# A change to a kernel

A Trainium2 kernel in raw Bass. Each change is traced through the code before it is run; then its result is given, and at the end why.

## The inputs

From the reference program:

~~~python
D_MODEL = 1024
BATCH = 1
SEQ = 512
DEPTH = 1
CONV_WIDTH = 512
CONV_KERNEL = 31
N_HEADS = 8
HEAD_K = 64
HEAD_V = 64
KEY_DIM = N_HEADS * HEAD_K
VAL_DIM = N_HEADS * HEAD_V
SHORT_CONV = 4
CHUNK = 64
N_GROUPS = 4
EXPERTS_PER_GROUP = 8
N_EXPERTS = N_GROUPS * EXPERTS_PER_GROUP
TOP_K = 2
D_EXPERT = 256
EPS = 1e-6
IN_SPLITS = (2 * CONV_WIDTH, KEY_DIM, KEY_DIM, VAL_DIM, VAL_DIM, N_HEADS, N_HEADS, D_MODEL, D_MODEL)
D_IN = 2 * CONV_WIDTH + 2 * KEY_DIM + 2 * VAL_DIM + 2 * N_HEADS + 2 * D_MODEL
kernel_name = 'hybrid_conformer_gdn_hiermoe'
_drawn_inputs = setup_inputs
def setup_inputs(seed: int = 0) -> dict:
    key = jax.random.key(seed)
    ks = jax.random.split(key, 24)
    L = DEPTH
    def nrm(k, shape, scale):
        return jax.random.normal(k, shape, dtype=jnp.float32) * scale
    def gain(k, shape):
        return 1.0 + 0.01 * jax.random.normal(k, shape, dtype=jnp.float32)
    dt = jnp.exp(jax.random.uniform(ks[12], (L, N_HEADS), minval=np.log(1e-3), maxval=np.log(1e-1)))
    return {
        'x': nrm(ks[0], (BATCH, SEQ, D_MODEL), 1.0),
        'norm_mix_gain': gain(ks[1], (L, D_MODEL)),
        'w_in': nrm(ks[2], (L, D_MODEL, D_IN), D_MODEL ** -0.5),
        'conv_dw_w': nrm(ks[3], (L, CONV_KERNEL, CONV_WIDTH), CONV_KERNEL ** -0.5),
        'conv_dw_b': nrm(ks[4], (L, CONV_WIDTH), 0.01),
        'conv_ln_gain': gain(ks[5], (L, CONV_WIDTH)),
        'conv_ln_bias': nrm(ks[6], (L, CONV_WIDTH), 0.01),
        'w_conv_out': nrm(ks[7], (L, CONV_WIDTH, D_MODEL), CONV_WIDTH ** -0.5),
        'gdn_conv_w': nrm(ks[8], (L, SHORT_CONV, 2 * KEY_DIM + VAL_DIM), SHORT_CONV ** -0.5),
        'gdn_a_log': jnp.log(jax.random.uniform(ks[9], (L, N_HEADS), minval=1.0, maxval=16.0)),
        'gdn_dt_bias': jnp.log(jnp.expm1(dt)),
        'gdn_norm_gain': gain(ks[10], (L, HEAD_V)),
        'w_gdn_out': nrm(ks[11], (L, VAL_DIM, D_MODEL), VAL_DIM ** -0.5),
        'w_out': nrm(ks[13], (L, D_MODEL, D_MODEL), D_MODEL ** -0.5),
        'norm_ffn_gain': gain(ks[14], (L, D_MODEL)),
        'w_router_group': nrm(ks[15], (L, D_MODEL, N_GROUPS), D_MODEL ** -0.5),
        'b_router_group': nrm(ks[16], (L, N_GROUPS), 0.01),
        'w_router_expert': nrm(ks[17], (L, D_MODEL, N_EXPERTS), D_MODEL ** -0.5),
        'b_router_expert': nrm(ks[18], (L, N_EXPERTS), 0.01),
        'w_expert_gate': nrm(ks[19], (L, N_EXPERTS, D_MODEL, D_EXPERT), D_MODEL ** -0.5),
        'w_expert_up': nrm(ks[20], (L, N_EXPERTS, D_MODEL, D_EXPERT), D_MODEL ** -0.5),
        'w_expert_down': nrm(ks[21], (L, N_EXPERTS, D_EXPERT, D_MODEL), D_EXPERT ** -0.5),
        'final_norm_gain': gain(ks[22], (D_MODEL,)),
    }
def setup_inputs(seed=0):
    import zlib
    import numpy as np
    out = dict(_drawn_inputs(seed))
    spreads = {}
    factors = {'norm_mix_gain': 3.958,
     'conv_dw_b': 3.702,
     'conv_ln_gain': 5.928,
     'conv_ln_bias': 6.505,
     'gdn_norm_gain': 3.866,
     'norm_ffn_gain': 3.301,
     'b_router_group': 5.264,
     'b_router_expert': 3.43,
     'final_norm_gain': 5.655}
    for name, (base, spread) in spreads.items():
        noise = np.random.default_rng([zlib.crc32(name.encode()), seed]).standard_normal(out[name].shape)
        drawn = base * np.exp(spread * noise) if base else spread * noise
        out[name] = __import__('jax').numpy.asarray(drawn.astype(out[name].dtype))
    for name, factor in factors.items():
        out[name] = (out[name] * factor).astype(out[name].dtype)
    return out
~~~

## The kernel

This version passes the check below. Parts that the changes do not touch are left out, as marked.

~~~python
from contextlib import ExitStack
import concourse.bass as bass
from concourse import mybir
F32 = mybir.dt.float32
FR = mybir.dt.float32r
I32 = mybir.dt.int32
ACT = mybir.ActivationFunctionType
ALU = mybir.AluOpType
AX = mybir.AxisListType
P = 128
EPS = 1e-6
NEG = -1e30
# ... lines 13 to 19 left out
    def tell(self, ins, name, by=1):
        ins.then_inc(self[name], by)
        self.count[name] = self.count.get(name, 0) + by
        return self.count[name]
def hybrid_layer(nc, a, out, h2_rows, y_rows, h2T_keep, CAP):
    _, T, D = a["x"].shape
    KT = D // P
    NT = T // P
    CW = a["w_conv_out"].shape[1]
    TAPS = a["conv_dw_w"].shape[1]
# ... lines 30 to 32 left out
    DK = VD // H
    NP = H // 2
    ST = a["gdn_conv_w"].shape[1]
    NG = a["w_router_group"].shape[2]
# ... lines 37 to 40 left out
    HALF = 512
    NH2 = D // HALF
    WSLOT = KT * HALF
# ... lines 44 to 59 left out
    NR = NG + NE
# ... lines 61 to 66 left out
    with ExitStack() as ctx:
        S = Signals(nc, ctx)
        tell = S.tell
        def wait(eng, name, n):
            if not isinstance(n, int) or n > 0:
                eng.wait_ge(S[name], n)
# ... lines 73 to 91 left out
        R_HT = take(KT * T)
        R_RING = take(3 * WSLOT)
# ... lines 94 to 102 left out
        R_UP = take(CF * (T + TAPS - 1))
        R_ACC = take(CF * T)
        R_TMP = take(4 * T)
        def parts(name, off, *shape, dt=FR):
# ... lines 107 to 109 left out
            with ExitStack() as below:
                if off > 0:
                    below.enter_context(nc.sbuf_tensor(f"{name}_below", [P, off], F32))
# ... lines 113 to 138 left out
        x1 = at(R_HT, NT, D)
# ... lines 140 to 171 left out
        ident = at(take(P), P)
# ... lines 173 to 187 left out
        g1 = at(take(KT), KT)
# ... lines 189 to 198 left out
        epsb = at(take(1), 1)
# ... lines 200 to 203 left out
        sm = {n: at(take(NT), NT) for n in ("ss1", "r1", "ss2", "r2", "ss3", "r3", "gm", "gs", "gp", "m1", "m2", "w1",
                                            "w2", "tt", "p1", "p2", "s1", "s2", "v1", "v2", "ix", "mx")}
# ... lines 206 to 209 left out
        wd = [at(o + 2 * EPART, JE, D) for o in slot_at]
        assert slot_at[-1] + ESLOT <= R_ZG and EPART == JE * D
        R_Y = R_ZG
        ysb = [at(R_Y + i * D, D) for i in range(2)]
# ... lines 214 to 219 stand in the diff
        wr_wide = [at(R_S2 + 2 * D + k * NR, NL) for k in range(KT)]
        o2 = R_S2 + 2 * D + KT * NR + NL - NR
        assert o2 + D <= R_RING + 3 * WSLOT
        R_HE = (R_UP + 3 * D, R_MASK)
# ... lines 224 to 228 left out
        h2T = at(R_RING + WSLOT, KT, T)
        h2T_all = at(slot_at[5], KT, T)
        h2 = at(R_UP, NT, D)
        rt = R_TMP
        NRT = NT * NE
        def rte(i):
            return at(rt + i * NRT, NT, NE)
        lg = at(rt + 10 * NRT, NT, NR)
# ... lines 237 to 252 left out
        ohg = at(rt + 10 * NRT + NT * NR, NT, NG)
        dg = at(rt + 10 * NRT + NT * NR + NT * NG, NT, NG)
        rbias = at(rt + 10 * NRT + NT * NR + 2 * NT * NG, NR)
        descg = at(rt + 10 * NRT + NT * NR + 2 * NT * NG + NR, NT, NG)
        ovf = at(rt + 10 * NRT + NT * NR + 3 * NT * NG + NR, 2)
        e0 = rt + 10 * NRT + NT * NR + 3 * NT * NG + NR + 2
# ... lines 259 to 264 left out
        KH = KT // 2
# ... lines 266 to 270 left out
        bank = [ctx.enter_context(nc.psum_tensor(f"bank{i}", [P, 512], F32))[:, :] for i in range(8)]
        steps = list(range(NFIX)) + [EXTRA] + list(range(NFIX, NE))
        NSTEP = len(steps)
        step_of = {s: i for i, s in enumerate(steps)}
# ... lines 275 to 304 left out
        def bc(ap, shape):
            return ap.to_broadcast(shape)
# ... lines 307 to 310 left out
        jobs = {}
# ... lines 312 to 354 left out
        def _(pe):
            used = [None] * 8
            order = list(range(8))
            held = []
            def begin(name, freed_by, b=None):
                if b is None:
                    b = next(i for i in order if i not in held)
                order.remove(b)
                order.append(b)
                if used[b] is not None:
                    wait(pe, *used[b])
                used[b] = freed_by
                jobs[name] = [b, None, None]
                return bank[b]
            def end(ins, name, fam):
                n = tell(ins, fam)
                jobs[name][1:] = [fam, n]
# ... lines 372 to 641 left out
            def scan_gate():
                half, m = halves.pop(0)
# ... lines 644 to 650 left out
            for c in range(NT):
                cs = slice(c * P, (c + 1) * P)
                if c > 0:
                    b = begin(("KS", c), ("st_ready", 2 * c - 1))
# ... lines 655 to 657 left out
                    end(ins, ("KS", c), "scan_mm")
                    b = begin(("QS", c), ("st_ready", 2 * c))
                    for p in range(NP):
                        ins = pe.matmul(b[:, p * P:(p + 1) * P], qT[:, p, cs], Sst[:, p, :], start=True, stop=True)
                    end(ins, ("QS", c), "QS_mm")
                scan_gate()
                b = begin(("VN", c), ("vn_ready", c + 1))
# ... lines 665 to 671 left out
                end(ins, ("VN", c), "scan_mm")
                scan_gate()
                wait(pe, "vn_ready", c + 1)
                if c < NT - 1:
                    b = begin(("DS", c), ("S_ready", 2 * c + 2))
# ... lines 677 to 680 left out
                    end(ins, ("DS", c), "scan_mm")
                b = begin(("OV", c), ("ov_read", c + 1))
# ... lines 683 to 686 left out
                end(ins, ("OV", c), "OV_mm")
# ... lines 688 to 694 left out
            for m in range(KT):
                b = begin(("yc", m), ("yc_ready", m + 1))
# ... lines 697 to 700 left out
                end(ins, ("yc", m), "yc_mm")
# ... lines 702 to 706 left out
            for m in range(KT):
                b = begin(("yd", m), ("yc_ready", KT + m + 1))
                wait(pe, "b_lo", KT + m + 1)
                for f in range(NP):
# ... lines 711 to 743 stand in the diff
                    for m in range(KT):
                        if c == 0:
                            wait(pe, "w_lo_v", NPC + 4 * p + m // 2 + 1)
                        if c == 0 and p == 0:
                            wait(pe, "br_lo", CF + m + 1)
# ... lines 749 to 763 stand in the diff
            pe.matmul(b[:, 0:NT * NE], triu_s, hot, start=True, stop=False)
            for d in range(1, NT):
                ins = pe.matmul(b[:, d * NE:NT * NE], ones, hot[:, 0:(NT - d) * NE], start=False, stop=(d == NT - 1))
            end(ins, "rank", "route_mm")
            b = begin("count", ("keys", 1), 5)
# ... lines 769 to 772 left out
            end(ins, "count", "route_mm")
            b = begin("rows", ("perm_ready", 3), 4)
# ... lines 775 to 780 left out
            end(ins, "rows", "route_mm")
            b = begin("order", ("sorted", 2), 5)
# ... lines 783 to 785 left out
            end(ins, "order", "route_mm")
            b = begin("rows_e", ("perm_ready", 5), 6)
            wait(pe, "perm_ready", 3)
            for q in range(2):
                ins = pe.transpose(b[0:NE, q * CAP:(q + 1) * CAP], rows_r[0:CAP, q, :], ident[0:CAP, 0:CAP])
            end(ins, "rows_e", "route_mm")
            b = begin("sorted", ("sorted", 8), 7)
# ... lines 793 to 802 left out
            end(ins, "sorted", "route_mm")
            for b in range(5):
                wait(pe, *used[b])
            def ex_tr(g):
# ... lines 807 to 809 left out
                for k in range(KT):
                    ins = pe.transpose(bank[k // KH][:, (k % KH) * n:(k % KH + 1) * n],
                                       hs[g % NHS][0:n, :].rearrange("p (q k) -> p k q", k=KT)[:, k, :], ident[0:n, 0:n])
                ins.then_inc(S["ex_tr"], 1)
            def ex_gu(i):
# ... lines 815 to 819 left out
                o = bank[2 + i % 2]
# ... lines 821 to 883 left out
            with pe.If(fv > 0):
# ... lines 885 to 890 left out
                wait(pe, "h2T_ready", 2 * NT - 1 + KT)
                with pe.Fori(0, NE) as e:
# ... lines 893 to 900 left out
                    for c in range(NT):
                        for hf in range(NH2):
                            if c == 0 and hf == 0:
                                pe.wait_ge(S["ov_hid"], e * JE + JE + 1)
                            pe.wait_ge(S["ov_acc"], e * 2 * NT + c * NH2 + hf + 1)
# ... lines 906 to 910 left out
        def ready(eng, name):
            b, fam, n = jobs[name]
            wait(eng, fam, n)
            return bank[b]
        @block.sync
        def _(sp):
# ... lines 917 to 919 left out
            sp.dma_start(g1, a["norm_mix_gain"][0].rearrange("(p k) -> p k", k=KT)).then_inc(S["ld_small"], 16)
# ... lines 921 to 936 left out
            for i, n in enumerate(("conv_dw_b", "conv_ln_gain", "conv_ln_bias")):
# ... lines 938 to 941 left out
            zeros = list(range(NZ))
# ... lines 943 to 965 left out
            wait(sp, *jobs[("VN", NT - 1)][1:])
# ... lines 967 to 972 left out
            for c in range(NT):
                sp.dma_start(x1[:, c, :], xv[c]).then_inc(S[f"ld_x{c}"], 16)
# ... lines 975 to 983 left out
                sp.dma_start(wd[j], wde[e]).then_inc(S[f"ld_d{j}"], 16)
            fixed = {e: HOME.index(e) for e in range(NFIX)}
            expert_dn(fixed[2], 2)
            expert_gu(fixed[3], 3, (0,))
# ... lines 988 to 995 stand in the diff
            expert_dn(fixed[3], 3)
            expert_gu(fixed[5], 5, (1,))
            expert_dn(fixed[5], 5)
            for c in range(NT - 1):
                wait(sp, "h2_ready", c + 1)
                sp.dma_start(h2_rows[c * P:(c + 1) * P, :], h2[:, c, :]).then_inc(S["st_h2"], 16)
            wait(sp, "wo_mm", 2 * NT)
            expert_gu(fixed[5], 5, (0,))
            expert_gu(fixed[2], 2)
            wait(sp, "h2_ready", NT + 1)
            sp.dma_start(h2_rows[(NT - 1) * P:NT * P, :], h2[:, NT - 1, :]).then_inc(S["st_h2"], 16)
# ... lines 1007 to 1013 stand in the diff
            expert_dn(fixed[1], 1)
            wait(sp, "sorted", 1)
            for s in steps[NFIX:]:
                o = 0 if s == EXTRA else col_of[s]
# ... lines 1018 to 1024 left out
            sp.dma_start(gain3, a["final_norm_gain"].partition_broadcast(P)).then_inc(S["ld_part2"], 16)
# ... lines 1026 to 1042 left out
            for c in range(NT):
                wait(sp, "out_ready", c + 1)
                sp.dma_start(ov[c], x1[:, c, :]).then_inc(S["st_out"], 16)
            wait(sp, "st_out", 16 * NT)
        @block.gpsimd
        def _(gp):
# ... lines 1049 to 1060 left out
            sel(ident, ones, [[1, P]], 0, -1, ALU.is_equal).then_inc(S["consts"], 1)
# ... lines 1062 to 1138 left out
            gp.dma_start(rbias[:, 0:NG], a["b_router_group"][0].partition_broadcast(P)).then_inc(S["ld_rbias"], 16)
            gp.dma_start(rbias[:, NG:NR], a["b_router_expert"][0].partition_broadcast(P)).then_inc(S["ld_rbias"], 16)
            gp.memset(at(o2 - (NL - NR), NL - NR), 0.0).then_inc(S["rconst"], 1)
            gp.iota(desc, [[0, NT], [-1, NE]], NE, 0, allow_small_or_imprecise_dtypes=True).then_inc(S["rconst"], 1)
            gp.iota(descg, [[0, NT], [-1, NG]], NG, 0, allow_small_or_imprecise_dtypes=True).then_inc(S["rconst"], 1)
            gp.iota(rank_row, [[1, CAP]], 0, 0, allow_small_or_imprecise_dtypes=True).then_inc(S["rconst"], 1)
            gp.iota(code_c[:, 0, :, :], [[0, 2], [P, NT]], 1, 1, allow_small_or_imprecise_dtypes=True)\
                .then_inc(S["rconst"], 1)
            gp.iota(code_c[:, 1, :, :], [[T, 2], [P, NT]], 1, 1, allow_small_or_imprecise_dtypes=True)\
                .then_inc(S["rconst"], 1)
# ... lines 1149 to 1151 left out
            sel(half_col, half_col, [[0, 1]], -HP, 1, fill=-2.0).then_inc(S["rconst"], 1)
            gp.iota(e_col, [[0, 1]], 0, 1, allow_small_or_imprecise_dtypes=True).then_inc(S["rconst"], 1)
            link(gp.iota(tie_row, [[-1, NE]], NE - 1, 0, allow_small_or_imprecise_dtypes=True))
            gp.iota(tie_row[:, 0:NFIX], [[-1, NFIX]], first, 0, allow_small_or_imprecise_dtypes=True)\
                .then_inc(S["rconst"], 1)
# ... lines 1157 to 1160 left out
            gp.tensor_tensor(tie_col, tie_col, rank, ALU.add).then_inc(S["rconst"], 1)
# ... lines 1162 to 1201 left out
        def _(act):
            def copy(dst, src, fam, **kw):
                return tell(act.activation(dst, src, ACT.Copy, **kw), fam)
            for c in range(NT):
                act.wait_ge(S[f"ld_x{c}"], 16)
                act.activation(at(R_QK + c * D, D), xs[:, c, :], ACT.Square,
                               accum_out=sm["ss1"][:, c:c + 1]).then_inc(S["ss"], 1)
                act.wait_ge(S["ss"], c + 1)
                if c == 0:
                    act.wait_ge(S["eps_ready"], 1)
                act.activation(sm["ss1"][:, c:c + 1], sm["ss1"][:, c:c + 1], ACT.Sqrt, scale=1.0 / D,
                               bias=epsb).then_inc(S["norms"], 1)
# ... lines 1214 to 1216 left out
            def hi_part(s):
                wait(act, *arrived[s // NPC])
                if slot_user(s) is not None:
                    wait(act, *jobs[("w", slot_user(s))])
                act.activation(as_raw(w_hi[pslot(s)], s), raw(s), ACT.Copy).then_inc(S["w_hi"], 1)
            act.wait_ge(S["ld_small"], 96)
            act.activation(ab_hi, wab, ACT.Copy).then_inc(S["h_hi"], 1)
# ... lines 1224 to 1226 left out
            def softplus():
# ... lines 1228 to 1232 left out
                act.activation(sp_a, sp_a, ACT.Exp, scale=-1.0).then_inc(S["sp"], 1)
                act.wait_ge(S["sp"], 3)
                act.activation(sp_a, sp_a, ACT.Ln, bias=1.0).then_inc(S["sp"], 1)
# ... lines 1236 to 1240 left out
            def squares(n):
# ... lines 1242 to 1244 left out
                act.activation(sq[n % 2], (kT, qT)[n // NP][:, n % NP, :], ACT.Square).then_inc(S["sq_ready"], 1)
            def head_norms(n):
                act.wait_ge(S["ss_mm"], NP * n + NP)
                src = bank[jobs["ss"][0]][:, n * SC:(n + 1) * SC]
                dst, scale, bias = ((nk, 1.0, epsb), (nq, float(DK), epsb64))[n]
# ... lines 1250 to 1290 left out
            def gbc(h):
                if h >= GRP:
                    wait(act, "G_mm", h - GRP + 1)
                for c in range(NT):
                    act.activation(gb[h % GRP][:, c, :], tril_s, ACT.Copy, scale=gt[:, c, h:h + 1]).then_inc(S["gb_ready"], 1)
# ... lines 1296 to 1381 left out
            def square(i):
# ... lines 1383 to 1385 left out
                act.activation(lsq[i % 2], acc[:, i, :], ACT.Square).then_inc(S["lsq_ready"], 1)
# ... lines 1387 to 1417 left out
            def branch_hi(i):
# ... lines 1419 to 1421 left out
                act.activation(b_hi[i % 2], branch_raw(i), ACT.Copy).then_inc(S["b_hi"], 1)
            for c in range(NT):
                gate_c(2 * c)
                if c == NT - 1:
                    wait(act, *jobs[("KS", NT - 1)][1:])
# ... lines 1427 to 1431 left out
                act.activation(o_s, o_t, ACT.Square).then_inc(S["osq"], 1)
                act.wait_ge(S["oss"], c + 1)
                act.activation(ors[:, c, :], oss[:, c, :], ACT.Sqrt, scale=1.0 / DK, bias=epsb).then_inc(S["osq"], 1)
                if c < 2:
                    for i in (2 * c, 2 * c + 1):
                        act.wait_ge(S["xc_ready"], CF + i + 1)
                        o = i * (TAPS + 3)
                        act.activation(acc[:, i, :], acc[:, i, :], ACT.Silu, scale=par[:, o + TAPS + 1:o + TAPS + 2],
                                       bias=par[:, o + TAPS + 2:o + TAPS + 3]).then_inc(S["u_ready"], 1)
                        act.wait_ge(S["u_ready"], i + 1)
                        act.activation(u_hi[:, i, :], acc[:, i, :], ACT.Copy).then_inc(S["br_hi"], 1)
                gate_c(2 * c + 1)
            def wo_high(hf, q):
                wait(act, *arrived[cidx[f"wo{hf}"]])
                ks = slice(2 * q, 2 * q + 2)
                act.activation(wo_hi[hf][q // 2][:, 2 * (q % 2):2 * (q % 2) + 2, :],
                               at(place[cidx[f"wo{hf}"]], KT, HALF)[:, ks, :], ACT.Copy).then_inc(S["w_hi"], 1)
            def y_high(m):
                act.wait_ge(S["y_ready"], m + 1)
                act.activation(y_hi[2 * m // KT][:, m % (KT // 2), :], yT[:, m, :], ACT.Copy).then_inc(S["br_hi"], 1)
# ... lines 1452 to 1454 left out
            act.activation(o_hi.rearrange("p f (c n) -> p f c n", c=NT), oT, ACT.Copy).then_inc(S["br_hi"], 1)
# ... lines 1456 to 1472 left out
            y_high(KT - 1)
            wait(act, "yd_mm", KT)
            for q in range(4):
                wo_high(0, q)
# ... lines 1477 to 1498 stand in the diff
            act.activation(sm["tt"], sm["tt"], ACT.Exp).then_inc(S["route_exp"], 1)
            def heT_copy(g):
                wait(act, "ex_tr", g + 1)
                if g in ring_of and ring_of[g] >= 2:
# ... lines 1503 to 1505 left out
                for half in range(2):
                    ins = act.activation(dst[:, half * KH:(half + 1) * KH, :],
                                         bank[half][:, 0:KH * n].rearrange("p (k n) -> p k n", k=KH), ACT.Copy)
                ins.then_inc(S["heT"], 1)
            def ex_silu(i):
                wait(act, "ex_gu", i + 1)
                wait(act, "ex_hid", i)
                o, n = bank[2 + i % 2], rows_of(steps[i])
# ... lines 1514 to 1518 left out
            def hidT_copy(i):
# ... lines 1520 to 1523 left out
                act.activation(dst, bank[4][:, 0:JE * rows_of(s)].rearrange("p (m n) -> p m n", m=JE), ACT.Copy)\
                    .then_inc(S["hidT"], 1)
            def ex_y(i):
                wait(act, f"st_y{i % 2}", 16 * (i // 2))
                n = rows_of(steps[i])
                if steps[i] in BROAD:
                    for hf in range(NH2):
                        wait(act, "ex_d", outs(i - 1) + hf + 1)
                        act.activation(ysb[i % 2][0:n, hf * HALF:(hf + 1) * HALF], bank[6 + hf][0:n, :], ACT.Copy)\
                            .then_inc(S["ex_y"], 1)
                else:
                    wait(act, "ex_d", outs(i))
                    act.activation(ysb[i % 2][:, 0:HALF], bank[6 + i % 2][:], ACT.Copy).then_inc(S["ex_y"], 1)
# ... lines 1537 to 1539 left out
            for i, s in enumerate(steps):
# ... lines 1541 to 1550 left out
            with act.If(fv > 0):
                for k in range(KT):
                    act.wait_ge(S["h2T_again"], k + 1)
                    act.activation(h2T_all[:, k, :], bank[k][:], ACT.Copy).then_inc(S["h2T_ready"], 1)
                with act.Fori(0, NE) as e:
                    for m in range(JE):
                        act.wait_ge(S["ex_gu"], 2 * (e * JE + m) + NSTEP + 1)
                        act.wait_ge(S["ov_hid"], e * JE + m + 1)
                        act.activation(osil, bank[0][:], ACT.Silu).then_inc(S["ex_sil"], 1)
# ... lines 1560 to 1568 stand in the diff
        def _(v):
            n_chain = [0]
            def link(ins):
                n_chain[0] += 1
                ins.then_inc(S["dve_chain"], 1)
                v.wait_ge(S["dve_chain"], n_chain[0])
            TT, TS, STT = v.tensor_tensor, v.tensor_scalar, v.scalar_tensor_tensor
            link(v.memset(epsb, EPS))
            v.memset(epsb64, EPS * DK).then_inc(S["eps_ready"], 1)
            for c in range(NT):
                v.wait_ge(S["norms"], c + 1)
                link(v.reciprocal(sm["r1"][:, c:c + 1], sm["ss1"][:, c:c + 1]))
                TS(xs[:, c, :], xs[:, c, :], sm["r1"][:, c:c + 1], None, ALU.mult).then_inc(S["xs_ready"], 1)
            v.wait_ge(S["ld_small"], 96)
            for k in range(KT):
                src = ready(v, ("hT", k))
                v.wait_ge(S["h_hi"], k + 1)
                tell(STT(out=h_lo[:, k, :], in0=src[:], scalar=g1[:, k:k + 1], in1=h_hi[:, k, :].bitcast(F32),
# ... lines 1587 to 1597 left out
            def dw(n):
                for _ in range(n):
# ... lines 1600 to 1603 left out
                    prev = bank[dw_bank[i % 2]][:]
                    into = prev if t < TAPS - 1 else acc[:, i, :]
                    if t == 0:
                        if i >= 2:
                            v.wait_ge(S["dw_done"], i - 1)
                        ins = TS(into, upad[:, i, 0:T], par[:, o:o + 1], par[:, o + TAPS:o + TAPS + 1], ALU.mult,
                                 ALU.add)
                    else:
                        v.wait_ge(S["dw_step"], n_tap[0] - 1 if t < TAPS - 1 else n_tap[0])
                        ins = STT(out=into, in0=upad[:, i, t:t + T], scalar=par[:, o + t:o + t + 1],
                                  in1=prev, op0=ALU.mult, op1=ALU.add)
# ... lines 1615 to 1656 left out
            TT(gt, sp_b, bc(alog.unsqueeze(1), [P, NT, H]), ALU.mult).then_inc(S["y_sp"], 1)
# ... lines 1658 to 1687 left out
            def decayed(h):
                kk = ready(v, ("KK", h))
# ... lines 1690 to 1781 left out
            for c in range(NT):
# ... lines 1783 to 1797 left out
                if c < NT - 1:
# ... lines 1799 to 1801 left out
                    for r in range(2):
                        rs = slice(DK * r, DK * r + DK)
                        dst = Sst[rs, :, DK * r:DK * r + DK]
                        if c > 0:
                            link(TT(dst, dst, bc(gls[rs, c, :].unsqueeze(2), [DK, NP, DK]), ALU.mult))
                            tell(TT(dst, dst, src[rs, :, DK * r:DK * r + DK], ALU.add), "S_ready")
# ... lines 1808 to 1811 left out
                if c > 0:
                    v.wait_ge(S["st_ready"], 2 * c)
                    tell(TT(o_t, o_t, src[:], ALU.add), "ov_read")
# ... lines 1815 to 1823 left out
                v.tensor_reduce(oss[:, c, :], heads(o_s), AX.X, ALU.add).then_inc(S["oss"], 1)
                if c > 0:
                    gated(c - 1)
            def wo_low(hf, q):
                v.wait_ge(S["w_hi"], LAST_PIECE + 1 + 4 * (1 - hf) + q + 1)
                ks = slice(2 * q, 2 * q + 2)
                half = slice(2 * (q % 2), 2 * (q % 2) + 2)
                TT(wo_lo[hf][q // 2][:, half, :], at(place[cidx[f"wo{hf}"]], KT, HALF)[:, ks, :],
                   wo_hi[hf][q // 2][:, half, :].bitcast(F32), ALU.subtract)\
# ... lines 1833 to 1851 left out
            for m_ in range(KT):
                src = ready(v, ("yd", m_))
                tell(TT(sig[1][:, m_, :], sig[1][:, m_, :], src[:], ALU.mult), "yc_ready")
                v.wait_ge(S["yc_ready"], KT + m_ + 1)
                TT(yT[:, m_, :], yT[:, m_, :], sig[1][:, m_, :], ALU.add).then_inc(S["y_ready"], 1)
                if m_ > 0:
                    y_low(m_ - 1)
# ... lines 1859 to 1865 stand in the diff
                xx = x1[:, c, hf * HALF:(hf + 1) * HALF]
                tell(TT(xx, xx, src[:], ALU.add), "x1_ready")
# ... lines 1868 to 1889 stand in the diff
            def first_max(dst, x, n, dsc, mx):
                link(v.tensor_reduce(sm[mx], x, AX.X, ALU.max))
                link(TT(dst, x, col(mx, n), ALU.is_equal))
                link(TT(dst, dst, dsc, ALU.mult))
                link(v.tensor_reduce(sm["ix"], dst, AX.X, ALU.max))
                link(TT(dst, dst, col("ix", n), ALU.is_equal))
            glog, elog = lg[:, :, 0:NG], lg[:, :, NG:NR]
            first_max(ohg, glog, NG, descg, "gm")
            TT(dg, glog, col("gm", NG), ALU.subtract).then_inc(S["route_dif"], 1)
            link(TS(ohg, ohg, -NEG, NEG, ALU.mult, ALU.add))
            link(TT(le.rearrange("p c (g e) -> p c g e", g=NG), elog.rearrange("p c (g e) -> p c g e", g=NG),
                    bc(ohg.unsqueeze(3), [P, NT, NG, EG]), ALU.add))
            first_max(oh1, le, NE, desc, "m1")
            link(STT(out=rtmp, in0=oh1, scalar=4 * NEG, in1=le, op0=ALU.mult, op1=ALU.add))
            first_max(oh2, rtmp, NE, desc, "m2")
            TT(Mx, oh1, oh2, ALU.add).then_inc(S["M_onehot"], 1)
            for r, oh in enumerate((oh1, oh2)):
                for q in range(2):
                    TT(codes[:, r, :, q, :], oh, bc(code_c[:, q, r, :].unsqueeze(2), [P, NT, NE]), ALU.mult)\
                        .then_inc(S["codes"], 1)
            TT(sm["tt"], sm["m2"], sm["m1"], ALU.subtract).then_inc(S["route_dif"], 1)
            v.wait_ge(S["route_exp"], 1)
            link(v.tensor_reduce(sm["gs"], dg, AX.X, ALU.add))
            v.wait_ge(S["route_exp"], 2)
            link(TS(sm["gp"], sm["tt"], 1.0, None, ALU.add))
            link(TT(sm["gp"], sm["gp"], sm["gs"], ALU.mult))
            link(v.reciprocal(sm["w1"], sm["gp"]))
            link(TT(sm["w2"], sm["w1"], sm["tt"], ALU.mult))
            src = ready(v, "rank")
            tell(v.tensor_copy(pos.rearrange("p a b -> p (a b)"), src[:, 0:NT * NE]), "routed")
            v.wait_ge(S["routed"], 2)
            v.wait_ge(S["M_onehot"], 1)
            v.wait_ge(S["codes"], 4)
            for r, oh in enumerate((oh1, oh2)):
                tmp, pr = (rtmp, rtmp2)[r], f"p{r + 1}"
                link(TT(tmp, oh, pos, ALU.mult))
                link(v.tensor_reduce(sm[pr], tmp, AX.X, ALU.add))
                for c in range(NT):
                    ins = TS(row_of[:, r, c, :], rank_row, sm[pr][:, c:c + 1], None, ALU.is_equal)
# ... lines 1929 to 1933 left out
            link(STT(out=key_row[0:NE, :], in0=src[0:NE, 0:NE], scalar=float(NE), in1=tie_row[0:NE, :], op0=ALU.mult,
                     op1=ALU.add))
            STT(out=key_col[0:NE, :], in0=src[0:NE, NE:NE + 1], scalar=float(NE), in1=tie_col[0:NE, :], op0=ALU.mult,
                op1=ALU.add).then_inc(S["keys"], 1)
            v.wait_ge(S["keys"], 1)
            link(TS(above[0:NE, :], key_row[0:NE, :], key_col[0:NE, :], None, ALU.is_gt))
            link(v.tensor_reduce(rank[0:NE, :], above[0:NE, :], AX.X, ALU.add))
            TS(perm[0:NE, :], rank_row[0:NE, 0:NE], rank[0:NE, :], None, ALU.is_equal).then_inc(S["perm_ready"], 1)
            TS(on_diag[0:NE, :], ident[0:NE, 0:NE], rank[0:NE, :], None, ALU.mult).then_inc(S["perm_ready"], 1)
            def row_index(codes_of, tmp):
                link(TS(tmp, codes_of, 0.0, NO_ROW, ALU.is_equal, ALU.mult))
                link(STT(out=tmp, in0=codes_of, scalar=-1.0, in1=tmp, op0=ALU.add, op1=ALU.add))
# ... lines 1946 to 1960 left out
            v.tensor_copy(both_e[0:NE], bc(o[:, :, 0:NARROW].unsqueeze(2), [NE, 2, 2, NARROW])).then_inc(S["perm_ready"], 1)
# ... lines 1962 to 1986 left out
            TS(wide_row, rank_of, float(NW), rest, ALU.is_lt, ALU.mult).then_inc(S["sorted"], 1)
            for limit, op, by in ((float(NFIX), ALU.is_lt, -rest), (0.0, ALU.is_equal, rest)):
                link(TS(above, rank_of, limit, by, op, ALU.mult))
                v.wait_ge(S["sorted"], 9)
                link(TT(wide_row, wide_row, above, ALU.add))
            for r, oh in enumerate((oh1, oh2)):
                tmp = (rtmp, rtmp2)[r]
                link(TT(tmp, oh, bc(wide_row.unsqueeze(1), [P, NT, NE]), ALU.mult))
                link(v.tensor_reduce(sm["mx"], tmp, AX.X, ALU.add))
                ins = STT(out=sm[f"v{r + 1}"], in0=sm[f"p{r + 1}"], scalar=-float(NARROW), in1=sm["mx"], op0=ALU.add,
# ... lines 1997 to 2000 left out
            for r, (oh, w) in enumerate(((oh1, "w1"), (oh2, "w2"))):
                vr = f"v{r + 1}"
                link(TT(sm["mx"], sm[w], sm[vr], ALU.mult))
                link(TT(sm["ix"], sm[w], sm["mx"], ALU.subtract))
                link(v.tensor_copy(sm[w], sm["mx"]))
                if r == 0:
                    link(TT(cov, oh, col("ix", NE), ALU.mult))
                else:
                    link(TT(rtmp, oh, col("ix", NE), ALU.mult))
                    link(TT(cov, cov, rtmp, ALU.add))
            link(TT(sm["mx"], sm["v1"], sm["v2"], ALU.add))
            link(TS(sm["mx"], sm["mx"], -1.0, 2.0, ALU.mult, ALU.add))
            v.tensor_reduce(ovf[:, 0:1], sm["mx"], AX.X, ALU.add).then_inc(S["route_dif"], 1)
            for i, s in enumerate(steps):
                wait(v, "ex_sil", i + 1)
                wait(v, "ex_ht", i)
                o, n = bank[2 + i % 2], rows_of(s)
# ... lines 2018 to 2026 left out
            with v.If(fv > 0):
# ... lines 2028 to 2033 left out
                with v.Fori(0, NE) as e:
                    for m in range(JE):
                        v.wait_ge(S["ex_gu"], 2 * (e * JE + m) + NSTEP + 2)
                        v.wait_ge(S["ex_sil"], e * JE + m + NSTEP + 1)
                        TT(ohid[:, m, :], osil, bank[1][:], ALU.mult).then_inc(S["ov_hid"], 1)
                    for c in range(NT):
                        for hf in range(NH2):
                            v.wait_ge(S["ex_d"], e * 2 * NT + c * NH2 + hf + outs(NSTEP - 1) + 1)
                            xx = x1[:, c, hf * HALF:(hf + 1) * HALF]
                            ins = STT(out=xx, in0=bank[2][:], scalar=cov[:, c, 0:1], in1=xx, op0=ALU.mult, op1=ALU.add)
                            ins.then_inc(S["ov_acc"], 1)
                    v.tensor_copy(rtmp[:, :, 0:NE - 1], cov[:, :, 1:NE]).then_inc(S["ov_shift"], 1)
                    v.wait_ge(S["ov_shift"], e * 2 + 2)
                    v.tensor_copy(cov[:, :, 0:NE - 1], rtmp[:, :, 0:NE - 1]).then_inc(S["ov_shift"], 1)
# ... lines 2048 to 2054 stand in the diff
                STT(out=x1[:, c, :], in0=x1[:, c, :], scalar=sm["gm"][:, c:c + 1], in1=gain3, op0=ALU.mult,
                    op1=ALU.mult).then_inc(S["out_ready"], 1)
            for c in range(NT):
                v.wait_ge(S[f"ld_x{c}"], 48)
                for r in range(2):
                    ins = STT(out=x1[:, c, :], in0=gath[c][:, r, :], scalar=sm[f"w{r + 1}"][:, c:c + 1], in1=x1[:, c, :],
                              op0=ALU.mult, op1=ALU.add)
# ... lines 2062 to 2068 left out
_INS = ['x', 'norm_mix_gain', 'w_in', 'conv_dw_w', 'conv_dw_b', 'conv_ln_gain', 'conv_ln_bias', 'w_conv_out',
        'gdn_conv_w', 'gdn_a_log', 'gdn_dt_bias', 'gdn_norm_gain', 'w_gdn_out', 'w_out', 'norm_ffn_gain',
        'w_router_group', 'b_router_group', 'w_router_expert', 'b_router_expert', 'w_expert_gate', 'w_expert_up',
# ... lines 2072 to 2091 left out
~~~

## The check

Each version is built for the chip and then run in the instruction-level simulator with its race detector on. The run must end, and the outputs must be finite and agree with the reference within bounds. A version can fail by a data race, a semaphore race, a deadlock, NaN or inf, wrong values, a read of memory that it has not written, or a refusal by the build. The simulator fills memory that was never written with NaN and refuses most reads of bytes that still belong to an earlier tile.

## Change 1, to the kernel above

~~~diff
--- before.py
+++ after.py
@@ -214,6 +214,7 @@
         R_S2 = R_RING + 2 * WSLOT
         assert R_Y + 2 * D <= R_UP
         gain2 = at(R_S2, D)
+        gcol = g1
         gain3 = at(slot_at[HOME[3]], D)
         wr = at(R_S2 + 2 * D, KT, NR)
         NL = 64
@@ -711,33 +712,31 @@
                     ins = split_product(b[:], (b_hi[m % 2][:, f, :], b_lo[m % 2][:, f, :]),
                                         (o_hi[:, f, :], o_lo[:, :, f, :]), f == 0, f == NP - 1)
                 end(ins, ("yd", m), "yd_mm")
-            def normed(c):
-                return "h2_ready", c + 1 + (c == NT - 1)
             def copied(c, half):
-                if (c, half) == (NT - 2, 0):
-                    return "h2_ready", NT
-                return "h2T_ready", 2 * c + half + (c < NT - 2)
-            def h2_tile(c):
-                for half in range(2):
-                    b = begin(("h2T", c, half), copied(c, half))
-                    wait(pe, *normed(c))
-                    for k in range(4):
-                        ins = pe.transpose(b[:, k * P:(k + 1) * P],
-                                           h2[:, c, :].rearrange("p (q k) -> p k q", k=KT)[:, 4 * half + k, :], ident)
-                    end(ins, ("h2T", c, half), "route_mm")
-            def logits_tile(c):
-                if c == 0:
-                    begin("logits", ("routed", 1))
-                    held.append(jobs["logits"][0])
-                    wait(pe, "ld_part2", 48)
+                if half == 1:
+                    return "h2T_ready", c + 1
+                return ("h2T_ready", NT + c + 1) if c < NT - 1 else ("h2_ready", NT)
+            def turn(c, half):
+                b = begin(("xT", c, half), copied(c, half))
+                wait(pe, "x1_ready", (1 - half) * NT + c + 1)
+                for k in range(KH):
+                    kk = half * KH + k
+                    ins = pe.transpose(b[:, k * P:(k + 1) * P], x1[:, c, kk * P:(kk + 1) * P], ident)
+                end(ins, ("xT", c, half), "route_mm")
+            def logits_half(c, half):
+                if half == 1:
+                    begin(("logits", c), ("x1_ready", NT + c + 2) if c < NT - 1 else ("routed", 1))
+                    held.append(jobs["logits", c][0])
+                    wait(pe, "wr_ready", 1)
                     wait(pe, "rconst", 1)
-                b = bank[jobs["logits"][0]]
-                for k in range(KT):
-                    if k % KH == 0:
-                        wait(pe, *copied(c, k // KH))
-                    ins = pe.matmul(b[:, c * NL:(c + 1) * NL], h2T[:, k, c * P:(c + 1) * P], wr_wide[k],
-                                    start=(k == 0), stop=(k == KT - 1))
-                end(ins, "logits", "route_mm")
+                b = bank[jobs["logits", c][0]]
+                wait(pe, *copied(c, half))
+                for k in range(half * KH, half * KH + KH):
+                    ins = pe.matmul(b[:, 0:NL], h2T[:, k, c * P:(c + 1) * P], wr_wide[k],
+                                    start=(k == KH), stop=(k == KH - 1))
+                if half == 0:
+                    end(ins, ("logits", c), "route_mm")
+                    held.clear()
             for p, hf in enumerate((1, 0)):
                 for c in range(NT):
                     b = begin(("wo", c, hf), ("x1_ready", p * NT + c + 1))
@@ -749,15 +748,15 @@
                         i, k = divmod(m, KT // 2)
                         ins = split_product(b[:], [y[i][:, k, c * P:(c + 1) * P] for y in (y_hi, y_lo)],
                                             [w[hf][i][:, k, :] for w in (wo_hi, wo_lo)], m == 0, m == KT - 1)
+                        if m == 2 and (p, c) != (0, 0):
+                            turn((c - 1) % NT, 1 if p == 0 or c == 0 else 0)
+                        if m == 6 and p == 1 and c > 0:
+                            logits_half(c - 1, 1)
+                            logits_half(c - 1, 0)
                     end(ins, ("wo", c, hf), "wo_mm")
-                    if p == 1 and c > 0:
-                        h2_tile(c - 1)
-                    if p == 1 and c > 1:
-                        logits_tile(c - 2)
-            logits_tile(NT - 2)
-            h2_tile(NT - 1)
-            logits_tile(NT - 1)
-            held.clear()
+            logits_half(NT - 1, 1)
+            turn(NT - 1, 0)
+            logits_half(NT - 1, 0)
             b = begin("rank", ("routed", 2))
             wait(pe, "M_onehot", 1)
             hot = Mx.rearrange("p c n -> p (c n)")
@@ -988,8 +987,9 @@
             wait(sp, "b_lo", KT)
             load(cidx["wo0"])
             sp.dma_start(gain2, a["norm_ffn_gain"][0].partition_broadcast(P)).then_inc(S["ld_part2"], 16)
-            sp.dma_start(wr[:, :, 0:NG], a["w_router_group"][0].rearrange("(p k) n -> p k n", k=KT)).then_inc(S["ld_part2"], 16)
-            sp.dma_start(wr[:, :, NG:NR], a["w_router_expert"][0].rearrange("(p k) n -> p k n", k=KT)).then_inc(S["ld_part2"], 16)
+            sp.dma_start(wr[:, :, 0:NG], a["w_router_group"][0].rearrange("(k p) n -> p k n", p=P)).then_inc(S["ld_part2"], 16)
+            sp.dma_start(wr[:, :, NG:NR], a["w_router_expert"][0].rearrange("(k p) n -> p k n", p=P)).then_inc(S["ld_part2"], 16)
+            sp.dma_start(gcol, a["norm_ffn_gain"][0].rearrange("(k p) -> p k", p=P), allow_slow_non_contiguous=True).then_inc(S["ld_part2"], 16)
             wait(sp, "yd_mm", KT)
             expert_gu(fixed[3], 3, (1,))
             wait(sp, "wo_mm", NT)
@@ -1007,7 +1007,7 @@
             expert_gu(fixed[0], 0)
             expert_gu(fixed[4], 4)
             expert_dn(fixed[4], 4)
-            wait(sp, *jobs["logits"][1:])
+            wait(sp, *jobs["logits", NT - 1][1:])
             expert_dn(fixed[0], 0)
             wait(sp, "ld_h0", 16)
             expert_gu(fixed[1], 1)
@@ -1477,22 +1477,26 @@
             junk = at(o2, D)
             act.wait_ge(S["yc_mm"], KT)
             act.wait_ge(S["yc_ready"], 2 * KT)
-            def h2T_copy(c):
-                for half in range(1 if c == NT - 2 else 0, 2):
-                    tell(act.activation(h2T[:, 4 * half:4 * half + 4, c * P:(c + 1) * P],
-                                        ready(act, ("h2T", c, half)).rearrange("p (k n) -> p k n", k=4), ACT.Copy),
-                         "h2T_ready")
-            for c in range(NT):
-                act.wait_ge(S["x1_ready"], NT + c + 1)
-                if c > 0:
-                    act.wait_ge(S["ss"], NT + c)
-                act.activation(junk, x1[:, c, :], ACT.Square, accum_out=sm["ss2"][:, c:c + 1]).then_inc(S["ss"], 1)
-                act.wait_ge(S["ss"], NT + c + 1)
-                act.activation(sm["ss2"][:, c:c + 1], sm["ss2"][:, c:c + 1], ACT.Sqrt, scale=1.0 / D,
-                               bias=epsb).then_inc(S["rms"], 1)
-                if c > 0:
-                    h2T_copy(c - 1)
-            h2T_copy(NT - 1)
+            def xT_copy(c, half):
+                tell(act.activation(h2T[:, KH * half:KH * half + KH, c * P:(c + 1) * P],
+                                    ready(act, ("xT", c, half)).rearrange("p (k n) -> p k n", k=KH), ACT.Copy),
+                     "h2T_ready")
+            for p, (hf, part) in enumerate(((1, "s1"), (0, "ss2"))):
+                for c in range(NT):
+                    act.wait_ge(S["x1_ready"], p * NT + c + 1)
+                    if p + c > 0:
+                        act.wait_ge(S["ss"], (p + 1) * NT + c)
+                    act.activation(junk[:, 0:HALF], x1[:, c, hf * HALF:(hf + 1) * HALF], ACT.Square,
+                                   accum_out=sm[part][:, c:c + 1]).then_inc(S["ss"], 1)
+                    if p == 1:
+                        act.wait_ge(S["ss"], 2 * NT + c + 1)
+                        if c == 0:
+                            act.wait_ge(S["x1_ready"], NT + 1)
+                            act.wait_ge(S["half_ss"], 1)
+                        act.activation(sm["ss2"][:, c:c + 1], sm["ss2"][:, c:c + 1], ACT.Sqrt, scale=1.0 / D,
+                                       bias=sm["s2"][:, c:c + 1]).then_inc(S["rms"], 1)
+                    if (p, c) != (1, NT - 1):
+                        xT_copy(c, hf)
             act.wait_ge(S["route_dif"], 1)
             act.activation(dg, dg, ACT.Exp).then_inc(S["route_exp"], 1)
             act.wait_ge(S["route_dif"], 2)
@@ -1560,9 +1564,9 @@
             for c in range(NT):
                 act.wait_ge(S["x2_ready"], c + 1)
                 if c > 0:
-                    act.wait_ge(S["ss"], 2 * NT + c)
+                    act.wait_ge(S["ss"], 3 * NT + c)
                 act.activation(at(R_UP, D), x1[:, c, :], ACT.Square, accum_out=sm["ss3"][:, c:c + 1]).then_inc(S["ss"], 1)
-                act.wait_ge(S["ss"], 2 * NT + c + 1)
+                act.wait_ge(S["ss"], 3 * NT + c + 1)
                 act.activation(sm["r3"][:, c:c + 1], sm["ss3"][:, c:c + 1], ACT.Sqrt, scale=1.0 / D,
                                bias=epsb).then_inc(S["rms"], 1)
         @block.vector
@@ -1859,7 +1863,8 @@
             y_low(KT - 1)
             for q in range(4):
                 wo_low(0, q)
-            v.wait_ge(S["ld_part2"], 48)
+            v.wait_ge(S["ld_part2"], 64)
+            TT(wr, wr, bc(gcol.unsqueeze(2), [P, KT, NR]), ALU.mult).then_inc(S["wr_ready"], 1)
             v.wait_ge(S["yc_mm"], KT)
             def add_half(c, hf):
                 src = ready(v, ("wo", c, hf))
@@ -1868,22 +1873,28 @@
             for c in range(NT):
                 v.wait_ge(S[f"ld_x{c}"], 32)
                 add_half(c, 1)
+            v.wait_ge(S["ss"], 2 * NT)
+            TS(sm["s2"], sm["s1"], 1.0 / D, EPS, ALU.mult, ALU.add).then_inc(S["half_ss"], 1)
+            v.wait_ge(S["ld_rbias"], 32)
+            v.wait_ge(S["rconst"], 10)
+            def logits_of(c):
+                src = ready(v, ("logits", c))
+                return STT(out=lg[:, c, :], in0=src[:, 0:NR], scalar=sm["r2"][:, c:c + 1], in1=rbias,
+                           op0=ALU.mult, op1=ALU.add)
             for c in range(NT):
+                if c > 0:
+                    logits_of(c - 1)
                 add_half(c, 0)
                 if c == NT - 1:
-                    src = ready(v, ("h2T", NT - 2, 0))
-                    v.tensor_copy(h2T[:, 0:KH, (NT - 2) * P:(NT - 1) * P], src.rearrange("p (k n) -> p k n", k=KH))\
+                    src = ready(v, ("xT", c, 0))
+                    v.tensor_copy(h2T[:, 0:KH, c * P:(c + 1) * P], src.rearrange("p (k n) -> p k n", k=KH))\
                         .then_inc(S["h2_ready"], 1)
                 v.wait_ge(S["rms"], c + 1)
                 link(v.reciprocal(sm["r2"][:, c:c + 1], sm["ss2"][:, c:c + 1]))
                 v.wait_ge(S["x1_ready"], NT + c + 1)
                 STT(out=h2[:, c, :], in0=x1[:, c, :], scalar=sm["r2"][:, c:c + 1], in1=gain2, op0=ALU.mult,
                     op1=ALU.mult).then_inc(S["h2_ready"], 1)
-            v.wait_ge(S["ld_rbias"], 32)
-            v.wait_ge(S["rconst"], 10)
-            src = ready(v, "logits")
-            tell(TT(lg, src[:, 0:NT * NL].rearrange("p (c n) -> p c n", c=NT)[:, :, 0:NR], bc(rbias.unsqueeze(1), [P, NT, NR]),
-                    ALU.add), "routed")
+            tell(logits_of(NT - 1), "routed")
             v.wait_ge(S["routed"], 1)
             def col(s, n):
                 return bc(sm[s].unsqueeze(2), [P, NT, n])
@@ -2048,7 +2059,7 @@
                     v.wait_ge(S["ov_shift"], e * 2 + 3)
                 v.wait_ge(S["ov_acc"], 2 * NT * NE + 1)
             v.engine_nop().then_inc(S["ov_over"], 1)
-            v.wait_ge(S["ld_part2"], 64)
+            v.wait_ge(S["ld_part2"], 80)
             def final(c):
                 v.wait_ge(S["rms"], NT + c + 1)
                 link(v.reciprocal(sm["gm"][:, c:c + 1], sm["r3"][:, c:c + 1]))
~~~

### Trace

1. Hunks in order.
   - `gcol = g1` aliases the [P, KT] gain tile.
   - PE: `turn` transposes raw `x1` halves. `logits_half` uses one bank per tile. Both are interleaved inside the `wo` groups at m=2 and m=6.
   - sp: `wr` is loaded as `(k p)`, `gcol` is added, and ld_part2 gains 16.
   - act: half-row squares go into `s1` and `ss2`, and `xT_copy` replaces `h2T_copy`. The final `ss` base becomes 3*NT.
   - DVE: `wr` is scaled (`wr_ready`), `s2` is formed (`half_ss`), `logits_of` runs per tile, and the ld_part2 waits become 64 and 80.

2. Algebra. The old logits were (x1·r2·gain2)@wr + bias. The new ones are r2·(x1@(g·wr)) + bias. `turn` takes columns `kk*P:(kk+1)*P`, so partition p of block kk holds feature kk*128+p. `wr` and `gcol` use `(k p)` with p=128, the same feature. Does anything else read `h2T` with the old order? `ex_tr` still transposes `hs` with `(q k)`, and the overflow path uses `h2T_all` from its own transposes. The layouts agree.

3. RMS. `s1` holds the half-1 sums, `s2 = s1/D + EPS`, and Sqrt(ss2/D + s2) is the full mean plus eps. The bias is a [P,1] tile, which ScalarE takes. `s2` is ready through `half_ss` 1, and in-order act carries that to c=1..3.

4. `ss` counts. The opening gives 1..4, p=0 gives 5..8, and p=1 gives 9..12. Waits: p=0,c=1 needs 5; p=1,c=0 needs 8; before the sqrt at c=0, 9. DVE waits 8 before reading all of `s1`. The final norm waits 12+c and 13+c, which match.

5. ld_part2. gain2, two `wr` DMAs and gcol give 64, and `gain3` gives 80. A wait for 64 is the sum of all four, and sp issues `gain3` only after `sorted` 1, which DVE raises behind this wait, so no partial count can satisfy it. The Trainium skill's DMA page says only the full increment proves landing, and this is the full one. The `gcol` DMA overwrites g1 after `b_lo` KT, whose producers follow the `h_lo` work that read g1.

6. `wr` scaling. DVE rewrites 288 columns in place after 64, then raises `wr_ready`. PE waits `wr_ready` 1 and `rconst` 1 (the 28 pad columns, 288..315) before `wr_wide`. wr_wide[7] covers 252..315, all written. The removed PE wait on ld_part2 48 is thus replaced.

7. `h2T_ready` counts. Act p=0 gives 1..4 for half 1, and p=1 c=0..2 gives 5..7. `copied(c,1)` = c+1, `copied(0,0)` = 5, `copied(2,0)` = 7. Tile 3 half 0 comes from DVE: h2_ready is 3 after three h2 rows, 4 after the copy (= NT), and 5 after the last row. The overflow wait `2 * NT - 1 + KT` still assumes 7, which holds.

8. Banks. Begins in order: wo0, wo1, xT01, wo2, xT11, wo3, xT21, wo0', xT31, wo1', xT00, lg0, wo2', xT10, lg1, wo3', xT20, lg2, lg3, xT30, rank.
   - Each takes the bank used eight begins earlier. An open `wo` group is at the tail of `order`, so nested begins never take it.
   - xT31 waits x1_ready 1, lg0 waits x1_ready 3, lg1 waits h2T_ready 3, lg3 waits h2T_ready 5 and rank waits x1_ready 7.
   - xT30 takes lg0's bank with x1_ready 6. `logits_of(0)` precedes `add_half(1,0)`, which makes 6, in VectorE's strict FIFO, so the read is over.
   - lg3 is held across `turn(3,0)`.
   - Start flags: k=KH starts and k=KH-1 ends, each group alone in its bank. The `first_mm` clearing of a whole bank harms no other group.

9. Does the interleaving deadlock?
   - p=0,c=1: PE at m=2 waits x1_ready 1, from wo0, already ended.
   - p=1,c=0: turn(3,1) waits 4. DVE then waits ss 8, which act raises before `xT_copy(3,1)`, so no cycle forms.
   - p=1,c=1: turn(0,0) waits 5. Act makes rms 1 and then h2T_ready 5, PE does lg0 at m=6, and DVE runs `logits_of(0)` before `add_half(1,0)`.
   - c=3: `logits_of(2)` needs h2T_ready 7, which needs x1_ready 7, already made. `add_half(3,0)` gives 8, turn(3,0) runs, DVE copies, and rms 4 comes from act without a copy in front. The chain closes.

10. DVE now waits `ld_rbias` 32 and `rconst` 10 before `add_half(0,0)`. Could gpsimd be gated on a later event? Its gates are left out. The old PE waited `rconst` 1, issued after the rbias DMAs, before wo(3,0). The gate before rbias therefore cannot need all of `wo`. The printed generators up to ten carry no visible wait.

11. Early writes. `h2T` (ring slot 1) is now written during p=0. The `wo` loads are whole ring-slot sized, and the raw readers `wo_low(0, q)` sit on DVE before x1_ready 1. Act's own `wo_high` comes earlier still. Slot 2 holds gain2 and wr. The addresses of wo_hi, wo_lo, y_hi and y_lo are not printed, so their absence from slot 1 and from `junk` is not fully proven. `lg` lies beside rbias in R_TMP, whose write was already allowed while `wo` p=1 ran.

12. x1 reads. turn(c,1) reads columns 512..1023 while DVE may write 0..511, which is disjoint. turn(c,0) waits NT+c+1, so the other half is final. `lg` slices 0..2 have no semaphore of their own, but `routed` 1 comes from a later instruction in VectorE's strict FIFO and is waited for before the first reduce.

13. Weighing. Counts, banks, layout and scaling all close. The riskiest new access is the early `h2T` write in slot 1. What remains is hidden placement. The forecast is that the version passes.

Verdict before the run: it passes the check (chance of passing: 80 in 100).

### Result

The version passed the check. It also gave the right result on a Trainium2 chip.

## Why change 1 passed

A near version failed with a data race:

~~~text
PsumBankConflict: PSUM bank conflict (core 0): DVE READ(bank7) and the earlier PE WRITE(bank7) both use PSUM bank 7, partitions 0-31, and nothing orders them: the earlier instruction is PE instruction #2144 and engine DVE is only synchronized with PE instructions through #2137.
Prior Instruction I-2706 :  PE Matmult out=[dt.float32@bank7_set+192:[[512, 128], [1, 64]]] in=[dt.float32@arena_set+14588:[[52800, 128], [1, 64]], dt.float32@arena_set+12160:[[52800, 128], [1, 128]]] start_tensor_calc=False stop_tensor_calc=False tile_size=(128, 128) tile_position=(0, 0) 
[cut]
~~~

From that version to this one (the hunks that bear on the fault; 2 others are left out):

~~~diff
--- before.py
+++ after.py
@@ -725,17 +725,17 @@
                 end(ins, ("xT", c, half), "route_mm")
             def logits_half(c, half):
-                if c == 0 and half == 1:
-                    begin("logits", ("routed", 1))
-                    held.append(jobs["logits"][0])
+                if half == 1:
+                    begin(("logits", c), ("x1_ready", NT + c + 2) if c < NT - 1 else ("routed", 1))
+                    held.append(jobs["logits", c][0])
                     wait(pe, "wr_ready", 1)
                     wait(pe, "rconst", 1)
-                b = bank[jobs["logits"][0]]
+                b = bank[jobs["logits", c][0]]
                 wait(pe, *copied(c, half))
                 for k in range(half * KH, half * KH + KH):
-                    ins = pe.matmul(b[:, c * NL:(c + 1) * NL], h2T[:, k, c * P:(c + 1) * P], wr_wide[k],
+                    ins = pe.matmul(b[:, 0:NL], h2T[:, k, c * P:(c + 1) * P], wr_wide[k],
                                     start=(k == KH), stop=(k == KH - 1))
                 if half == 0:
-                    end(ins, "logits", "route_mm")
-                    jobs["logits", c] = list(jobs["logits"])
+                    end(ins, ("logits", c), "route_mm")
+                    held.clear()
             for p, hf in enumerate((1, 0)):
                 for c in range(NT):
@@ -1880,7 +1879,6 @@
             v.wait_ge(S["rconst"], 10)
             def logits_of(c):
-                b, fam, n = jobs["logits", c]
-                wait(v, fam, n)
-                return STT(out=lg[:, c, :], in0=bank[b][:, c * NL:c * NL + NR], scalar=sm["r2"][:, c:c + 1], in1=rbias,
+                src = ready(v, ("logits", c))
+                return STT(out=lg[:, c, :], in0=src[:, 0:NR], scalar=sm["r2"][:, c:c + 1], in1=rbias,
                            op0=ALU.mult, op1=ALU.add)
             for c in range(NT):
~~~

The easiest place to break is the VectorE read of one tile's logits while TensorE writes the next tile's. `logits_of(c - 1)` now runs inside the tile loop, and in the failing near version every tile went to `bank[jobs["logits"][0]]`. Its message names a PE write at `bank7_set+192`. Since 192 = 3·64, that is tile 3, and the DVE read is likely `logits_of(2)`, at columns 128 to 163. The columns are disjoint, but the checker counts the bank and partitions. The PSUM page of the Trainium skill says the same of chip hardware: one bank and quadrant, two engines, whatever the address. The read waited only for tile 2's end, and nothing made tile 3's half-1 matmuls wait for the read.

The passing version calls `begin(("logits", c), ...)` for each tile, and least-recent rotation gives tile 3 another bank than tile 2. Reuse is guarded by `("x1_ready", NT + c + 2)`. `logits_of(c)` stands before `add_half(c + 1, 0)` on VectorE, and that add raises this count. So `turn(NT - 1, 0)`, which takes tile 0's bank, waits for 6, after tile 0's read. The last bank is freed by `("routed", 1)`, raised by the read itself. The old kernel could share one bank because its single read came after all the logits matmuls.

The trace in hindsight. The forecast was right. Step 8 decided it: one bank for each tile, and the wait for x1_ready 6 before tile 0's bank is reused. Its order of begins and its waits 1, 3, 3, 5, 7 and 6 recount correctly. One phrase of step 8 is false: "An open `wo` group is at the tail of `order`". When a logits bank is begun at m=6, the xT bank is at the tail and the `wo` bank is next to it. Step 10 inferred the gpsimd gates from left-out lines, step 11 left the places of `wo_hi`, `wo_lo`, `y_hi` and `y_lo` open, and step 2 took the overflow transposes on trust. The pass settles the gates and the placement for the tested run; whether the overflow branch ran is not shown.

To carry over. When one read after a loop becomes a read per tile between matmuls, check that the next tile's matmuls use another PSUM bank or wait for the read, since disjoint columns do not help. Then check that each bank's freed-by count is raised by the read, by a later compute instruction on the same engine, by or after an explicit drain of that engine, or by an engine that has waited for the read.
